# A change to a kernel

A Trainium2 kernel in raw Bass. Each change is traced through the code before it is run; then its result is given, and at the end why.

## The inputs

From the reference program:

~~~python
D_MODEL = 1024
BATCH = 1
SEQ = 512
DEPTH = 1
DEC_BATCH = 8
DEC_SEQ = 16
PAST_LEN = 512
CHUNK = 64
Q_BLOCK = 128
GDN_HEADS = 4
GDN_DK = 128
GDN_DV = 128
CONV_W = 4
DIFF_HEADS = 4
DIFF_DK = 64
DIFF_DV = 128
ROT_DIM = DIFF_DK // 4
ROPE_THETA = 500000.0
D_FF = 2816
EPS = 1e-6
GDN_QK = GDN_HEADS * GDN_DK
GDN_V = GDN_HEADS * GDN_DV
CONV_CH = 2 * GDN_QK + GDN_V
DIFF_QK = DIFF_HEADS * 2 * DIFF_DK
DIFF_V = DIFF_HEADS * DIFF_DV
MIX_WIDTH = GDN_V + DIFF_V
IN_SPLITS = [CONV_CH,
             CONV_CH + GDN_HEADS,
             CONV_CH + 2 * GDN_HEADS,
             CONV_CH + 2 * GDN_HEADS + GDN_V,
             CONV_CH + 2 * GDN_HEADS + GDN_V + DIFF_QK,
             CONV_CH + 2 * GDN_HEADS + GDN_V + 2 * DIFF_QK]
IN_COLS = IN_SPLITS[-1] + DIFF_V
kernel_name = 'hymba_gdn_diffattn_macaron_stream_step'
_drawn_inputs = setup_inputs
def setup_inputs(seed: int = 0) -> dict:
    key = jax.random.key(seed)
    ks = jax.random.split(key, 32)
    nrm = lambda i, shape, s: jax.random.normal(ks[i], shape, jnp.float32) * s
    dt = jnp.exp(jax.random.uniform(ks[9], (DEPTH, GDN_HEADS), jnp.float32, math.log(1e-3), math.log(1e-1)))
    return {
        'x_prompt': nrm(0, (BATCH, SEQ, D_MODEL), 1.0),
        'x_sample': nrm(1, (DEC_BATCH, DEC_SEQ, D_MODEL), 1.0),
        'cache_k': nrm(2, (DEPTH, DEC_BATCH, PAST_LEN, DIFF_HEADS, 2, DIFF_DK), 1.0),
        'cache_v': nrm(3, (DEPTH, DEC_BATCH, PAST_LEN, DIFF_HEADS, DIFF_DV), 1.0),
        'state_gdn': nrm(4, (DEPTH, DEC_BATCH, GDN_HEADS, GDN_DK, GDN_DV), 1.0),
        'state_conv': nrm(5, (DEPTH, DEC_BATCH, CONV_W - 1, CONV_CH), 1.0),
        'ffn1_norm': 1.0 + nrm(6, (DEPTH, D_MODEL), 0.02),
        'ffn1_w_gu': nrm(7, (DEPTH, D_MODEL, 2 * D_FF), D_MODEL ** -0.5),
        'ffn1_w_down': nrm(8, (DEPTH, D_FF, D_MODEL), D_FF ** -0.5),
        'mix_norm': 1.0 + nrm(10, (DEPTH, D_MODEL), 0.02),
        'w_in': nrm(11, (DEPTH, D_MODEL, IN_COLS), D_MODEL ** -0.5),
        'conv_w': nrm(12, (DEPTH, CONV_W, CONV_CH), CONV_W ** -0.5),
        'a_log': jnp.log(jax.random.uniform(ks[13], (DEPTH, GDN_HEADS), jnp.float32, 1.0, 16.0)),
        'dt_bias': dt + jnp.log(-jnp.expm1(-dt)),
        'gdn_out_norm': 1.0 + nrm(14, (DEPTH, GDN_DV), 0.02),
        'q_norm': 1.0 + nrm(15, (DEPTH, DIFF_DK), 0.02),
        'k_norm': 1.0 + nrm(16, (DEPTH, DIFF_DK), 0.02),
        'lambda_q': nrm(17, (DEPTH, 2, DIFF_DK), 0.1),
        'lambda_k': nrm(18, (DEPTH, 2, DIFF_DK), 0.1),
        'diff_out_norm': 1.0 + nrm(19, (DEPTH, DIFF_DV), 0.02),
        'w_out': nrm(20, (DEPTH, MIX_WIDTH, D_MODEL), MIX_WIDTH ** -0.5),
        'ffn2_norm': 1.0 + nrm(21, (DEPTH, D_MODEL), 0.02),
        'ffn2_w_gu': nrm(22, (DEPTH, D_MODEL, 2 * D_FF), D_MODEL ** -0.5),
        'ffn2_w_down': nrm(23, (DEPTH, D_FF, D_MODEL), D_FF ** -0.5),
    }
def setup_inputs(seed=0):
    import zlib
    import numpy as np
    out = dict(_drawn_inputs(seed))
    spreads = {}
    factors = {'ffn1_norm': 4.52,
     'gdn_out_norm': 8.0,
     'q_norm': 6.048,
     'lambda_q': 2.824,
     'lambda_k': 3.833,
     'diff_out_norm': 6.214,
     'ffn2_norm': 8.0}
    for name, (base, spread) in spreads.items():
        noise = np.random.default_rng([zlib.crc32(name.encode()), seed]).standard_normal(out[name].shape)
        drawn = base * np.exp(spread * noise) if base else spread * noise
        out[name] = __import__('jax').numpy.asarray(drawn.astype(out[name].dtype))
    for name, factor in factors.items():
        out[name] = (out[name] * factor).astype(out[name].dtype)
    return out
~~~

## The kernel

This version passes the check below. Parts that the changes do not touch are left out, as marked.

~~~python
import math
from contextlib import ExitStack
import numpy as np
import concourse.bass as bass
from concourse import mybir
F32 = mybir.dt.float32
F32R = mybir.dt.float32r
ALU = mybir.AluOpType
ACT = mybir.ActivationFunctionType
AX = mybir.AxisListType
P = 128
D = 1024
KT = D // P
PROMPT = 512
STREAMS, STEP = 8, 16
TOK = PROMPT + STREAMS * STEP
TT = TOK // P
# ... lines 18 to 20 left out
EPS = 1e-6
BANK = 512
ARENA = 16640
ARENA_END = 229368
IN_COLS = 3592
HEADS = 4
DK = 64
MAPS = 2
CONV_T = 12
# ... lines 30 to 43 left out
CONST, CONST_COLS = const_layout()
# ... lines 45 to 72 left out
        self.nc, self.at, self.end = nc, start, end
# ... lines 74 to 80 left out
def raw(t):
    return t.bitcast(F32)
def build(nc, io):
    ctx = ExitStack()
    sem = lambda name: ctx.enter_context(nc.semaphore(name))
    with ctx:
        keep = Region(nc, ARENA, ARENA_END)
        x_tok = keep.put("x_tok", [P, TT, D])
        h_at = keep.at
        hT_hi = keep.put("hT_hi", [P, KT, TOK], F32R)
        hT_lo = keep.put("hT_lo", [P, KT, TOK], F32R)
        h_end = keep.at
        gain_at = keep.at
        gain = keep.put("gain", [P, D])
        x_norm = keep.put("x_norm", [P, 2, D])
        sq_junk = keep.put("sq_junk", [P, D])
        scratch_end = keep.at
        stats = keep.put("stats", [P, 4, TT])
        consts = keep.put("consts", [P, CONST_COLS])
# ... lines 100 to 102 left out
        ident = const("ident")
# ... lines 104 to 127 left out
        wd[1][0] = nc.alloc_sbuf_tensor_at("wd10", [P, 2, BANK], F32, offset=over_ring.at) \
            if over_ring.at + 4096 <= ring_end else x_norm[:, 0, :].rearrange("p (a b) -> p a b", a=2)
# ... lines 130 to 136 stand in the diff
            def __init__(self, of, base):
                self.sem, self.base = of, base
            def __call__(self, n):
                return self.sem, self.base + n
        norm_sems = {n: sem(f"norm_{w}") for n, w in dict(
            sq="mean_square",
            var="inverse",
            rstd="root",
            xn="scaled",
# ... lines 146 to 152 stand in the diff
                self.sq, self.var, self.rstd, self.xn = (
                    Count(norm_sems[n], NORM_STEPS[n] * rounds) for n in ("sq", "var", "rstd", "xn"))
                self.tr, self.hi, self.lo = (
                    Count(norm_sems[n], NORM_STEPS[n] * r) for n in ("tr", "hi", "lo"))
        ffn_sems = {n: sem(f"ffn_{w}") for n, w in dict(
            hi="gate_up_hi", lo="gate_up_lo",
# ... lines 159 to 169 left out
        class Ffn:
            def __init__(self, r, norm):
# ... lines 172 to 174 left out
                (self.hi, self.lo, self.mm, self.silu, self.a, self.dhi, self.dlo, self.dmm,
                 self.out, self.res) = (Count(ffn_sems[n], FFN_STEPS[n] * r) for n in
# ... lines 177 to 241 stand in the diff
            return psum[b], psum[b + 1]
        def ffn_sync(sp, s, w_gu, w_down, before=None):
            gu = w_gu.rearrange("(k p) c -> p k c", p=P)
            def load(j, slot):
                for which in range(2):
                    sp.dma_start(raw_gu[:, slot, which],
                                 gu[:, :, bass.ds(which * FF + j * P, P)]).then_inc(s.w[slot].sem, 16)
# ... lines 249 to 257 left out
            with sp.Fori(1, FT // 2) as pair:
                j = 2 * pair
                for slot in range(2):
                    sp.wait_ge(*s.lo(2 * (j + slot) - 2))
# ... lines 262 to 272 left out
        def gu_split_act(act, s, j, slot):
            act.wait_ge(*s.w[slot](16 * (j - slot) + 32))
            for which in range(2):
                nc.scalar.activation(gu_hi[:, slot, which], raw_gu[:, slot, which],
                                     ACT.Copy).then_inc(s.hi.sem, 1)
        def gu_split_dve(dve, s, j, slot):
            for which in range(2):
                dve.wait_ge(*s.hi(2 * j + which + 1))
                nc.vector.tensor_tensor(gu_lo[:, slot, which], raw_gu[:, slot, which],
                                        raw(gu_hi[:, slot, which]), ALU.subtract)\
                    .then_inc(s.lo.sem, 1)
        def ffn_act(act, s):
# ... lines 285 to 307 left out
            act.wait_ge(*s.lo(2 * FT))
# ... lines 309 to 313 left out
            for half in range(2):
                for c, (a, b) in enumerate(CH):
# ... lines 316 to 329 left out
                    with act.Fori(a // 2, b // 2) as pair:
                        j = 2 * pair
# ... lines 332 to 338 stand in the diff
                for part in range(2):
                    dve.wait_ge(*s.silu(2 * j + part + 1))
                    nc.vector.tensor_tensor(aT[:, j, part * HALF:(part + 1) * HALF],
                                            silu_gate[:, slot, part * HALF:(part + 1) * HALF],
                                            u[part][:, 0:HALF], ALU.mult).then_inc(s.a.sem, 1)
            gu_split_dve(dve, s, 1, 1)
            hidden(0, 0)
            with dve.Fori(1, FT // 2) as pair:
                j = 2 * pair
                gu_split_dve(dve, s, j, 0)
                hidden(j - 1, 1)
                gu_split_dve(dve, s, j + 1, 1)
                hidden(j, 0)
            def down_split(half, c, j, slot):
                a, _ = CH[c]
                n = 2 * (half * FT + j)
                dve.wait_ge(*s.dhi(n + 1))
                nc.vector.tensor_tensor(a_lo[:, slot, :], aT[:, j, :], raw(a_hi[:, slot, :]),
                                        ALU.subtract).then_inc(s.dlo.sem, 1)
                dve.wait_ge(*s.dhi(n + 2))
                nc.vector.tensor_tensor(wd_lo[:, slot, :], wd[half][c][:, j - a, :],
                                        raw(wd_hi[:, slot, :]), ALU.subtract).then_inc(s.dlo.sem, 1)
            down_split(0, 0, 0, 0)
            hidden(FT - 1, 1)
            down_split(0, 0, 1, 1)
            for half in range(2):
                for c, (a, b) in enumerate(CH):
                    if half == 0 and c == 0:
                        continue
                    with dve.Fori(a // 2, b // 2) as pair:
                        j = 2 * pair
                        for slot in range(2):
                            down_split(half, c, j + slot, slot)
# ... lines 372 to 378 stand in the diff
            cols = x_tok[:, t, half * BANK:(half + 1) * BANK]
            nc.vector.scalar_tensor_tensor(cols, psum[(half * TT + t) % 8], 0.5, cols,
                                           ALU.mult, ALU.add).then_inc(s.res.sem, 1)
# ... lines 382 to 386 left out
        def ffn_pe(pe, s):
# ... lines 388 to 396 left out
            pe.wait_ge(*s.n.lo(2 * TT))
            for slot in range(2):
                pe.wait_ge(*s.lo(2 * slot + 2))
                gate_up(slot, slot)
            with pe.Fori(1, FT // 2) as pair:
                j = 2 * pair
                for slot in range(2):
                    pe.wait_ge(*s.lo(2 * (j + slot) + 2))
# ... lines 405 to 448 left out
        q_tok = mixm.put("q_tok", [P, TT, BANK])
# ... lines 450 to 478 left out
        Rm, nwT, u_sb, S_p = (g2.put(n, H4) for n in "Rm nwT u_sb S_p".split())
        tx_at = g2.at
        Tm, Xm = g2.put("Tm", H4), g2.put("Xm", H4)
# ... lines 482 to 487 left out
        qd_exp = [wide("qd_exp0", ge_at), wide("qd_exp1", tx_at)]
        S_s = [g2.put("S_s0", [P, STREAMS, P]), wide("S_s1", ARENA)]
        w_exp = [g2.put("w_exp0", [P, STREAMS, P]), wide("w_exp1", ARENA + 4096)]
# ... lines 491 to 501 left out
        V_c = [V_c, nc.alloc_sbuf_tensor_at("V_c1", [P, 4, BANK], F32, offset=v_at)]
        V_n = [a2.put("V_n0", [STEP, BANK]), a1.put("V_n1", [STEP, BANK])]
        p_at = a2.at
        pr = a2.put("pr", [P, 2, BANK])
        ps = nc.alloc_sbuf_tensor_at("ps", [P, PAST + STEP], F32, offset=p_at)
# ... lines 507 to 513 stand in the diff
        o_hi = wout.put("o_hi", [P, 2, BANK], F32R)
        o_lo = wout.put("o_lo", [P, 2, BANK], F32R)
        mn, on = Norm(1), Norm(2)
        N = {n: sem(n) for n in """
# ... lines 518 to 523 left out
            scaled pooled tr_scaled act_T kbT_ready diff decay_exp decay kk masked ct r0 t0 t0c x_mm
            x_copied level_mm level_upd w_mm nw u_mm u_copied o_mm o_copied S_ready S_stored
            exp_ready zero_exp u4_mm ue_ready o4_mm oc4 ss_ready gls
# ... lines 527 to 533 stand in the diff
        s_K = [sem(f"k_cache_loaded{i}") for i in range(2)]
        s_V = [sem(f"v_cache_loaded{i}") for i in range(2)]
        s_ss_in = [sem(f"stream_state_loaded{i}") for i in range(2)]
        s_ss_out = [sem(f"stream_state_stored{i}") for i in range(2)]
        x_mid = nc.dram_tensor("x_mid", [TOK, D], F32, kind="Internal").ap()
        w_in = io["w_in"][0].rearrange("(k p) c -> p k c", p=P)
        w_out = io["w_out"][0].rearrange("(k p) c -> p k c", p=P)
        V = nc.vector
# ... lines 542 to 548 left out
        def conv_sync(sp):
            rows = conv_rows[:]
            sp.wait_ge(*f1.res(2 * TT))
            sp.dma_start(rows[0:24, :], io["state_conv"][0].rearrange("b w c -> (b w) c"))\
                .then_inc(N["conv_rows_loaded"], 16)
            sp.dma_start(rows[24:28, :], io["conv_w"][0]).then_inc(N["conv_rows_loaded"], 16)
# ... lines 555 to 558 left out
            sp.wait_ge(*mn.lo(2 * TT))
            for dst, src in ((gdn_gain[:], io["gdn_out_norm"].to_broadcast([P, P])),
# ... lines 561 to 568 left out
                sp.dma_start(dst, src).then_inc(N["params_loaded"], 16)
            sp.dma_start(x_mid[0:PROMPT, :].rearrange("(t p) c -> p t c", p=P), x_tok[:, 0:4, :])\
                .then_inc(N["x_spilled"], 16)
            sp.dma_start(x_mid[PROMPT:TOK, :], x_tok[:, 4, :]).then_inc(N["x_spilled"], 16)
# ... lines 573 to 576 left out
                    load(j + slot, slot)
            sp.wait_ge(N["conv_lo"], CONV_T - 1)
# ... lines 579 to 586 stand in the diff
                sp.dma_start(raw_b[:, hg % 2],
                             w_in[:, 4 * kh:4 * kh + 4, Z_COL + BANK * g:Z_COL + BANK * (g + 1)])\
                    .then_inc(s_gw[hg % 2], 16)
            sp.wait_ge(N["qk_done"], 4)
            sp.wait_ge(N["group_evac"], 3 * TT)
            for name, dims, src in (("k", "(h m d)", k_tok), ("v", "(h d)", v_tok)):
                row = dims[1:-1]
                sp.dma_start(io[f"{name}_prompt"][0, 0].rearrange(f"(t p) {row} -> p t {dims}", p=P),
                             src[:, 0:4, :]).then_inc(N["kv_stored"], 16)
                sp.dma_start(io[f"{name}_sample"][0].rearrange(f"b s {row} -> (b s) {dims}"),
                             src[:, 4, :]).then_inc(N["kv_stored"], 16)
        def conv_act(act):
# ... lines 599 to 602 left out
            def pad(j, slot):
                act.wait_ge(N["conv_product"], j + 1)
                a, b = psum[2 * slot], psum[2 * slot + 1]
                x = xp[:, slot, :]
                for dst, src in ((x[:, 3:3 + HALF], a[:, 0:HALF]),
# ... lines 608 to 610 left out
                    nc.scalar.activation(dst, src, ACT.Copy).then_inc(N["conv_padded"], 1)
# ... lines 612 to 618 left out
            with act.Fori(1, CONV_T // 2) as pair:
                j = 2 * pair
                act.wait_ge(N["conv_product"], j - 1)
# ... lines 622 to 693 left out
        def conv_pe(pe):
# ... lines 695 to 699 left out
            def product(j, slot):
# ... lines 701 to 706 left out
                last.then_inc(N["conv_product"], 1)
            pe.wait_ge(*mn.lo(2 * TT))
# ... lines 709 to 717 left out
            pe.wait_ge(N["conv_lo"], CONV_T + 1)
            pe.wait_ge(N["conv_padded"], 3 * (CONV_T - 1))
            product(CONV_T, 0)
            pe.wait_ge(N["conv_sum"], 11 * CONV_T)
            for i in range(3):
                for c in range(4):
                    last = nc.tensor.transpose(psum[5 + i][0:27, c * P:(c + 1) * P],
                                               tail[:, 4 * i + c, :], ident)
                last.then_inc(N["tail_transposed"], 1)
        GROUPS = (1, 2, 3, 0)
        def group_act(act):
            def split(n):
# ... lines 730 to 735 stand in the diff
                m = i * TT + t
                if m < 2:
                    act.wait_ge(N["conv_sum"], 11 * CONV_T)
                else:
                    act.wait_ge(N["row_sums"], m - 1)
                act.wait_ge(N["group_evac"], m + 1)
                nc.scalar.activation(sq_rows[m % 2][:], (q_tok, k_tok)[i][:, t, :], ACT.Square)\
                    .then_inc(N["row_squares"], 1)
# ... lines 744 to 765 left out
        def evac(act, i, t):
            act.wait_ge(N["group_step"], (i + 1) * KT)
# ... lines 768 to 960 left out
        def gate_act(act):
# ... lines 962 to 972 left out
            for dst, src in ((G_EC, G_CUM), (G_ER, G_E), (G_ET, G_TOT)):
                nc.scalar.activation(gt(dst), gt(src), ACT.Exp).then_inc(N["gate_act"], 1)
# ... lines 975 to 992 left out
        LV = [7, 7, 7, 7, 4]
        CTB = [sum(LV[:t]) for t in range(TT + 1)]
        UPB = [sum(2 * (v - 1) - 1 for v in LV[:t]) for t in range(TT + 1)]
        XB = [sum(v - 1 for v in LV[:t]) for t in range(TT + 1)]
        b4 = lambda bank: psum[bank].rearrange("p (h d) -> p h d", d=P)
        hc = lambda h: slice(h * P, (h + 1) * P)
        def gdn_dve(dve, t):
# ... lines 1000 to 1003 left out
            V.tensor_tensor(Xm[:], k4, f(G_RK), ALU.mult).then_inc(N["scaled"], 1)
            V.tensor_tensor(CT[1][:], k4, f(G_KB), ALU.mult).then_inc(N["scaled"], 1)
# ... lines 1006 to 1011 stand in the diff
            dve.wait_ge(N["tr_scaled"], 5 * t + 5)
            V.tensor_tensor(ET[:], b4(6), f(G_CUM), ALU.subtract).then_inc(N["diff"], 1)
# ... lines 1014 to 1020 left out
            dve.wait_ge(N["kk"], 2 * t + 1)
            V.tensor_tensor(LT[:], b4(7), ET[:], ALU.mult).then_inc(N["masked"], 1)
            dve.wait_ge(N["kk"], 2 * t + 2)
            V.tensor_tensor(QKT[:], b4(5), ET[:], ALU.mult).then_inc(N["masked"], 1)
            yield
            dve.wait_ge(N["ct"], CTB[t] + 1)
            V.tensor_tensor(Rm[:], over(ident, HEADS), CT[0][:], ALU.subtract).then_inc(N["r0"], 1)
            yield
# ... lines 1029 to 1044 stand in the diff
            dve.wait_ge(N["u_mm"], t + 1)
            V.tensor_copy(u_sb[:], b4(5)).then_inc(N["u_copied"], 1)
# ... lines 1047 to 1049 left out
            for h in range(HEADS):
                V.scalar_tensor_tensor(S_p[:, h, :], S_p[:, h, :], gates[:, G_ET, t, h:h + 1],
                                       psum[7][:, hc(h)], ALU.mult, ALU.add)\
# ... lines 1053 to 1058 stand in the diff
            act.wait_ge(N["tr_scaled"], 5 * t + 3)
            nc.scalar.activation(qnT[:], b4(7), ACT.Copy).then_inc(N["act_T"], 1)
            act.wait_ge(N["tr_scaled"], 5 * t + 4)
            nc.scalar.activation(qdT[:], b4(5), ACT.Copy).then_inc(N["act_T"], 1)
            yield
            act.wait_ge(N["diff"], 2 * t + 2)
            if t == 4:
                nc.scalar.activation(gls[:], b4(6)[:, :, STEP - 1::STEP], ACT.Exp)\
                    .then_inc(N["gls"], 1)
# ... lines 1068 to 1074 stand in the diff
                act.wait_ge(N["x_mm"], XB[t] + l)
                nc.scalar.activation(Xm[:], b4(7), ACT.Copy).then_inc(N["x_copied"], 1)
                yield
                yield
            act.wait_ge(N["w_mm"], t + 1)
            nc.scalar.activation(nwT[:], b4(7), ACT.Copy, scale=-1.0).then_inc(N["nw"], 1)
            yield
            if t < 4:
                yield
                act.wait_ge(N["o_mm"], 2 * t + 1)
                nc.scalar.activation(tok[:, t, 0:4, :], b4(6), ACT.Copy).then_inc(N["o_copied"], 1)
                yield
        def gdn_pool(pool, t):
# ... lines 1088 to 1097 left out
            for i in range(LV[t]):
                if i == 2:
                    pool.wait_ge(N["r0"], t + 1)
                if i >= 3:
                    pool.wait_ge(N["x_mm"], XB[t] + i - 2)
# ... lines 1103 to 1108 stand in the diff
                    pe.wait_ge(N["o_copied"], t)
                if i == 2 and t:
                    pe.wait_ge(N["S_ready"], 4 * t + 1)
                for h in range(HEADS):
                    last = nc.tensor.transpose(psum[bank][:, hc(h)], src[:, h, :], ident)
# ... lines 1114 to 1131 left out
            last.then_inc(N["kk"], 1)
# ... lines 1133 to 1136 left out
            last.then_inc(N["kk"], 1)
            yield
            yield
            pe.wait_ge(N["r0"], t + 1)
# ... lines 1141 to 1144 left out
            last.then_inc(N["t0"], 1)
            yield
            n = LV[t] - 1
            for l in range(1, n + 1):
                pe.wait_ge(N["ct"], CTB[t] + l + 1)
# ... lines 1150 to 1169 stand in the diff
            pe.wait_ge(N["pooled"], 3 * t + 1)
            for h in range(HEADS):
                last = nc.tensor.matmul(psum[7][:, hc(h)], kbg[:, h, :], Rm[:, h, :], start=True,
                                        stop=True)
            last.then_inc(N["w_mm"], 1)
# ... lines 1175 to 1203 left out
        def streams_pool(pool):
            st = io["state_gdn"][0]
            def load(h):
                if h >= 2:
                    pool.wait_ge(s_ss_out[h % 2], 16 * (h // 2))
# ... lines 1209 to 1215 stand in the diff
                pool.dma_start(io["gdn_sample"][0][:, h].rearrange("b k v -> k b v"),
# ... lines 1217 to 1248 left out
        def streams_act(act):
            yield
            for h in range(HEADS):
                yield
                act.wait_ge(N["o4_mm"], h + 1)
                nc.scalar.activation(tok[:, 4, h, :], psum[6][:, hc(h)], ACT.Copy)\
# ... lines 1255 to 1265 stand in the diff
                dve.wait_ge(N["zero_exp"], 2 * s + 2)
                if h >= 2:
                    dve.wait_ge(N["o4_mm"], h - 1)
                V.tensor_copy(diag(w_exp[s]), nwT[:, h, :].rearrange("p (b s) -> p b s", s=STEP))\
# ... lines 1270 to 1274 left out
            for h in range(HEADS):
                S = S_s[h % 2]
# ... lines 1277 to 1279 left out
                V.tensor_copy(u_sb[:, h, :], psum[6][:, hc(h)]).then_inc(N["ue_ready"], 1)
# ... lines 1281 to 1288 left out
                for half in range(2):
                    part = S[:, 4 * half:4 * half + 4, :]
# ... lines 1291 to 1312 left out
                V.tensor_tensor(zt, zt, o, ALU.mult).then_inc(N["og_done"], 1)
# ... lines 1314 to 1543 left out
        def cache_act(act):
# ... lines 1545 to 1551 left out
            def probs(b):
# ... lines 1553 to 1555 left out
                nc.scalar.activation(ps[:], psum_flat[:, 0:PAST + STEP], ACT.Exp, bias=soft[:, 10:11],
                                     scale=DK ** -0.5, accum_out=soft[:, 11:12])\
# ... lines 1558 to 1586 left out
        def cache_dve(dve):
# ... lines 1588 to 1615 left out
            for b in range(STREAMS):
# ... lines 1617 to 1627 left out
                if b + 1 < STREAMS:
                    combine(b + 1)
                yield
        OUT_TILES = [range(0, 4), range(4, 5)]
        def diff_out_act(act, part):
# ... lines 1633 to 1642 stand in the diff
            nc.scalar.activation(gates[:, G_SSQ, a:b], gates[:, G_SSK, a:b], ACT.Sqrt)\
                .then_inc(N["od_act"], 1)
            for t in tiles:
                yield
        def diff_out_dve(dve, part):
            tiles = OUT_TILES[part]
            a, b = tiles[0], tiles[-1] + 1
            n = (0, 8)[part]
            g = lambda i: gates[:, i, a:b]
# ... lines 1652 to 1658 stand in the diff
            yield
            dve.wait_ge(N["od_act"], (5, 7)[part])
            link(dve, "od_chain", n + 4, V.tensor_scalar(g(G_E), g(G_SSQ), 1.0 - LAM_INIT, None,
                                                         ALU.mult))
            for t in tiles:
                o = q_tok[:, t, :].rearrange("p (h d) -> p h d", d=P)
                link(dve, "od_chain", n + 5 + t - a, V.tensor_tensor(
                    o, o, bc(gates[:, G_E, t, :], P), ALU.mult))
                V.tensor_tensor(o, o, over(diff_gain[:], HEADS), ALU.mult).then_inc(N["od_done"], 1)
                yield
        def wout_pool(pool):
            pool.wait_ge(N["og_done"], TT)
# ... lines 1671 to 1676 left out
            pool.dma_start(x_tok[:, 4, :], x_mid[PROMPT:TOK, :]).then_inc(N["x_back"], 16)
        def wout_sync(sp):
            sp.wait_ge(N["kt_mm"], 4 * STREAMS)
            sp.wait_ge(N["spv_mm"], STREAMS)
            sp.dma_start(raw_o[1][:], w_out[:, :, BANK:D]).then_inc(s_wo[1], 16)
# ... lines 1682 to 1698 stand in the diff
                if n == KT + 1:
# ... lines 1700 to 1715 stand in the diff
                    if k == 0 and half == 1 and (TT + t) % 8 < TT:
# ... lines 1717 to 1723 stand in the diff
        def attention_steps(eng, groups, heads, prompt, cache):
            yield from groups(eng)
# ... lines 1726 to 1739 left out
        def by_turns(attention, delta):
# ... lines 1741 to 1746 left out
            finish(delta)
        def finish(steps):
            for _ in steps:
                pass
# ... lines 1751 to 1762 stand in the diff
            conv_sync(sp)
            cache_sync(sp)
            wout_sync(sp)
            ffn_sync(sp, f2, io["ffn2_w_gu"][0], io["ffn2_w_down"][0], N["wo_res"])
            sp.wait_ge(*f2.res(2 * TT))
# ... lines 1768 to 1773 left out
        def _(pool):
            pool.wait_ge(N["tail_rows"], 3)
            pool.dma_start(io["conv_prompt"][0, 0], conv_out[0:3, :]).then_inc(N["tail_stored"], 16)
# ... lines 1777 to 1779 left out
            for t in range(TT):
                gdn_pool(pool, t)
                if t == 3:
                    pool.wait_ge(N["S_ready"], 17)
                    pool.dma_start(io["gdn_prompt"][0, 0].rearrange("h k v -> k h v"), S_p[:])\
                        .then_inc(N["S_stored"], 16)
            streams_pool(pool)
            wout_pool(pool)
# ... lines 1788 to 1794 stand in the diff
            conv_act(act)
# ... lines 1796 to 1825 stand in the diff
            pe.wait_ge(s_const, 16)
            norm_pe(pe, f1.n)
            ffn_pe(pe, f1)
            norm_pe(pe, mn)
# ... lines 1830 to 1837 stand in the diff
INPUTS = """x_prompt x_sample cache_k cache_v state_gdn state_conv ffn1_norm ffn1_w_gu ffn1_w_down
    mix_norm w_in conv_w a_log dt_bias gdn_out_norm q_norm k_norm lambda_q lambda_k diff_out_norm
    w_out ffn2_norm ffn2_w_gu ffn2_w_down""".split()
OUTPUTS = {
    "y_prompt": (1, PROMPT, D), "y_sample": (STREAMS, STEP, D),
# ... lines 1843 to 1847 left out
def kernel(**inputs):
# ... lines 1849 to 1851 left out
    arrays, io = {}, {}
    consts, rotary = constants()
    for name, a in [(n, inputs[n]) for n in INPUTS] + [("consts", consts), ("rotary", rotary)]:
        a = np.ascontiguousarray(a)
        arrays[name] = a
        io[name] = nc.dram_tensor(name, a.shape, mybir.dt.from_np(a.dtype), kind="ExternalInput").ap()
    for name, shape in OUTPUTS.items():
        io[name] = nc.dram_tensor(name, shape, F32, kind="ExternalOutput").ap()
# ... lines 1860 to 1862 left out
~~~

## The check

Each version is built for the chip and then run in the instruction-level simulator with its race detector on. The run must end, and the outputs must be finite and agree with the reference within bounds. A version can fail by a data race, a semaphore race, a deadlock, NaN or inf, wrong values, a read of memory that it has not written, or a refusal by the build. The simulator fills memory that was never written with NaN and refuses most reads of bytes that still belong to an earlier tile.

## Change 1, to the kernel above

~~~diff
--- before.py
+++ after.py
@@ -130,7 +130,7 @@
         psum_all = ctx.enter_context(nc.psum_tensor("psum_all", [P, 8, BANK], F32))
         psum = [psum_all[:, i, :] for i in range(8)]
         s_const = sem("const_loaded")
-        s_x = sem("x_loaded")
+        s_x = [sem(f"x_loaded{i}") for i in range(4)]
         s_gain = [sem(f"gain_loaded{i}") for i in range(3)]
         s_y = sem("y_stored")
         class Count:
@@ -146,7 +146,7 @@
             tr="transposed",
             hi="hi",
             lo="lo").items()}
-        NORM_STEPS = dict(sq=TT, var=2, rstd=1, xn=TT, tr=2 * TT, hi=2 * TT, lo=2 * TT)
+        NORM_STEPS = dict(sq=TT, var=2 * TT, rstd=TT, xn=TT, tr=2 * TT, hi=2 * TT, lo=2 * TT)
         class Norm:
             def __init__(self, r):
                 rounds = r - (r == 3)
@@ -177,65 +177,93 @@
                                         "hi lo mm silu a dhi dlo dmm out res".split())
         f1, f2 = Ffn(0, Norm(0)), Ffn(1, Norm(3))
         def norm_act(act, s, x_ready, ahead=lambda act: None):
-            for t in range(TT):
+            def square(t):
                 x_ready(act, t)
                 if t:
                     act.wait_ge(*s.sq(t))
                 nc.scalar.activation(sq_junk[:], x_tok[:, t, :], ACT.Square,
                                      accum_out=stats[:, 0, t:t + 1]).then_inc(s.sq.sem, 1)
-            act.wait_ge(*s.var(2))
-            nc.scalar.activation(stats[:, 2, :], stats[:, 1, :], ACT.Sqrt).then_inc(s.rstd.sem, 1)
+            def root(t):
+                act.wait_ge(*s.var(2 * t + 2))
+                nc.scalar.activation(stats[:, 2, t:t + 1], stats[:, 1, t:t + 1], ACT.Sqrt)\
+                    .then_inc(s.rstd.sem, 1)
+            square(0)
+            square(1)
+            root(0)
+            square(2)
+            root(1)
+            square(3)
+            root(2)
+            split_act(act, s, 0, 2)
+            square(4)
+            root(3)
+            split_act(act, s, 2, 4)
+            root(4)
             ahead(act)
-            split_act(act, s)
-        def split_act(act, s):
-            for n in range(2 * TT):
+            split_act(act, s, 4, 2 * TT)
+        def split_act(act, s, first, end):
+            for n in range(first, end):
                 t, half = n // 2, n % 2
                 act.wait_ge(*s.tr(n + 1))
                 nc.scalar.activation(
                     hT_hi[:, 4 * half:4 * half + 4, t * P:(t + 1) * P],
                     psum[n % 4].rearrange("p (k c) -> p k c", k=4), ACT.Copy).then_inc(s.hi.sem, 1)
-        def norm_dve(dve, s, ahead=lambda dve: None):
-            dve.wait_ge(*s.sq(TT))
-            nc.vector.tensor_scalar(stats[:, 3, :], stats[:, 0, :], 1.0 / D, EPS, ALU.mult,
-                                    ALU.add).then_inc(s.var.sem, 1)
-            dve.wait_ge(*s.var(1))
-            nc.vector.reciprocal(stats[:, 1, :], stats[:, 3, :]).then_inc(s.var.sem, 1)
-            dve.wait_ge(*s.rstd(1))
+        def norm_dve(dve, s, gain_ready, residual=lambda t: None, ahead=lambda dve: None):
+            def inverse(t):
+                dve.wait_ge(*s.sq(t + 1))
+                nc.vector.tensor_scalar(stats[:, 3, t:t + 1], stats[:, 0, t:t + 1], 1.0 / D, EPS,
+                                        ALU.mult, ALU.add).then_inc(s.var.sem, 1)
+                dve.wait_ge(*s.var(2 * t + 1))
+                nc.vector.reciprocal(stats[:, 1, t:t + 1], stats[:, 3, t:t + 1])\
+                    .then_inc(s.var.sem, 1)
             def scale(t):
+                dve.wait_ge(*s.rstd(t + 1))
                 if t >= 2:
                     dve.wait_ge(*s.tr(2 * (t - 1)))
                 nc.vector.scalar_tensor_tensor(x_norm[:, t % 2, :], x_tok[:, t, :],
                                                stats[:, 2, t:t + 1], gain[:], ALU.mult,
                                                ALU.mult).then_inc(s.xn.sem, 1)
+            residual(0)
+            residual(1)
+            inverse(0)
+            residual(2)
+            inverse(1)
+            dve.wait_ge(gain_ready, 16)
             scale(0)
-            for t in range(TT):
-                if t + 1 < TT:
-                    scale(t + 1)
-                if t == 2:
-                    ahead(dve)
-                split_dve(dve, s, t)
+            residual(3)
+            inverse(2)
+            scale(1)
+            residual(4)
+            split_dve(dve, s, 0)
+            inverse(3)
+            scale(2)
+            split_dve(dve, s, 1)
+            inverse(4)
+            scale(3)
+            ahead(dve)
+            split_dve(dve, s, 2)
+            scale(4)
+            split_dve(dve, s, 3)
+            split_dve(dve, s, 4)
         def split_dve(dve, s, t):
-            if True:
-                for half in range(2):
-                    n = 2 * t + half
-                    dve.wait_ge(*s.hi(n + 1))
-                    cols = (slice(None), slice(4 * half, 4 * half + 4), slice(t * P, (t + 1) * P))
-                    nc.vector.tensor_tensor(
-                        hT_lo[cols], psum[n % 4].rearrange("p (k c) -> p k c", k=4),
-                        raw(hT_hi[cols]), ALU.subtract).then_inc(s.lo.sem, 1)
-        def norm_pe(pe, s, src=lambda t, c: x_norm[:, t % 2, c:c + P], ready=None):
+            for half in range(2):
+                n = 2 * t + half
+                dve.wait_ge(*s.hi(n + 1))
+                cols = (slice(None), slice(4 * half, 4 * half + 4), slice(t * P, (t + 1) * P))
+                nc.vector.tensor_tensor(
+                    hT_lo[cols], psum[n % 4].rearrange("p (k c) -> p k c", k=4),
+                    raw(hT_hi[cols]), ALU.subtract).then_inc(s.lo.sem, 1)
+        def norm_pe(pe, s):
             for n in range(2 * TT):
                 t, half = n // 2, n % 2
-                if ready is not None:
-                    ready(pe, t, half)
-                elif half == 0:
+                if half == 0:
                     pe.wait_ge(*s.xn(t + 1))
                 if n >= 4:
                     pe.wait_ge(*s.lo(n - 3))
                 for k in range(4):
                     c = (4 * half + k) * P
                     last = nc.tensor.transpose(psum[n % 4][:, k * P:(k + 1) * P],
-                                               src(t, c), ident)
+                                               x_norm[:, t % 2, c:c + P], ident)
                 last.then_inc(s.tr.sem, 1)
         def bank_pair(which, slot):
             b = 4 * slot + 2 * which
@@ -332,7 +360,7 @@
                         for slot in range(2):
                             act.wait_ge(*s.dmm(half * (FT - 1) + j + slot - 1))
                             down_split(half, c, j + slot, slot)
-        def ffn_dve(dve, s):
+        def ffn_dve(dve, s, finish=True):
             def hidden(j, slot):
                 dve.wait_ge(*s.mm(2 * j + 2))
                 u = bank_pair(1, slot)
@@ -372,7 +400,7 @@
                     if half == 1 and c == 0:
                         for t in range(TT):
                             residual(dve, s, 0, t)
-            for t in range(TT):
+            for t in range(TT if finish else 0):
                 residual(dve, s, 1, t)
         def residual(dve, s, half, t):
             dve.wait_ge(*s.out(half * TT + t + 1))
@@ -507,7 +535,8 @@
         Cm = nc.alloc_sbuf_tensor_at("Cm", [P, P], F32, offset=p_at + 3072)
         pT = a1.put("pT", [P, BANK])
         pTn = a2.put("pTn", [STEP, P])
-        od_sq = nc.alloc_sbuf_tensor_at("od_sq", [P, TT, BANK], F32, offset=h_at)
+        od_sq = nc.alloc_sbuf_tensor_at("od_sq", [P, 4, BANK], F32, offset=h_at)
+        od_sq4 = nc.alloc_sbuf_tensor_at("od_sq4", [P, 1, BANK], F32, offset=d_at)
         raw_o = [nc.alloc_sbuf_tensor_at(f"raw_o{i}", [P, KT, BANK], F32, offset=at)
                  for i, at in enumerate((tok_at, k_at))]
         wout = Region(nc, d_end - 8192, d_end)
@@ -527,7 +556,7 @@
             og_chain og_act og_done
             qbd_zero qkT_mm qkT_copied sc_mm nmax probs pcomb p_tr p_copied pv_mm pv_copied att_chain
             kt_mm kt_copied ssc_mm s_nmax s_probs s_comb sp_mm sp_copied spv_mm
-            od_chain od_act od_done wo_hi wo_lo wo_step wo_res
+            od_chain od_act od_done wo_hi wo_lo wo_step wo_out wo_res
             """.split()}
         s_cvw = [sem(f"conv_loaded{i}") for i in range(2)]
         s_gw = [sem(f"group_loaded{i}") for i in range(2)]
@@ -579,8 +608,9 @@
             load(CONV_T, 0)
             for hg in range(8):
                 g, kh = GROUPS[hg // 2], hg % 2
-                if hg < 2:
+                if hg == 0:
                     sp.wait_ge(N["conv_lo"], CONV_T + 1)
+                elif hg == 1:
                     sp.wait_ge(N["conv_product"], CONV_T + 1)
                 else:
                     sp.wait_ge(N["group_lo"], 4 * (hg - 1))
@@ -730,6 +760,8 @@
                 act.wait_ge(s_gw[n // 4 % 2], 16 * (n // 8 + 1))
                 if n >= 2:
                     act.wait_ge(N["group_step"], n - 1)
+                else:
+                    act.wait_ge(N["conv_product"], CONV_T + 1)
                 nc.scalar.activation(b_hi[:, n % 2], raw_b[:, n // 4 % 2, n % 4], ACT.Copy)\
                     .then_inc(N["group_hi"], 1)
             def square(i, t):
@@ -1006,6 +1038,7 @@
             V.tensor_tensor(CT[0][:], q4, f(G_RQ), ALU.mult).then_inc(N["scaled"], 1)
             V.tensor_tensor(qd[:], q4, f(G_QD), ALU.mult).then_inc(N["scaled"], 1)
             V.tensor_copy(gbc[:], f(G_G)).then_inc(N["scaled"], 1)
+            yield
             dve.wait_ge(N["tr_scaled"], 5 * t + 2)
             V.tensor_copy(kbT[:], b4(6)).then_inc(N["kbT_ready"], 1)
             yield
@@ -1029,16 +1062,20 @@
             yield
             n = LV[t] - 1
             for l in range(1, n + 1):
+                u = UPB[t] + 2 * (l - 1)
+                if l > 1:
+                    dve.wait_ge(N["t0"], XB[t] + l)
+                    V.tensor_copy(Rm[:], b4(6)).then_inc(N["level_upd"], 1)
                 yield
                 dve.wait_ge(N["level_mm"], XB[t] + l)
                 if l == 1:
                     dve.wait_ge(N["t0c"], t + 1)
-                    dve.wait_ge(N["r0"], t + 1)
                 else:
-                    dve.wait_ge(N["level_upd"], UPB[t] + 2 * (l - 1))
+                    dve.wait_ge(N["level_upd"], u)
                 if l < n:
                     V.tensor_tensor(Tm[:], Tm[:], b4(5), ALU.subtract).then_inc(N["level_upd"], 1)
-                V.tensor_tensor(Rm[:], Rm[:], b4(6), ALU.subtract).then_inc(N["level_upd"], 1)
+                else:
+                    V.tensor_tensor(Rm[:], Rm[:], b4(6), ALU.subtract).then_inc(N["level_upd"], 1)
                 yield
             yield
         def gdn_state_dve(dve, t):
@@ -1053,6 +1090,7 @@
                     .then_inc(N["S_ready"], 1)
             yield
         def gdn_act(act, t):
+            yield
             act.wait_ge(N["tr_scaled"], 5 * t + 1)
             nc.scalar.activation(knT[:], b4(5), ACT.Copy).then_inc(N["act_T"], 1)
             yield
@@ -1068,7 +1106,7 @@
             nc.scalar.activation(ET[:], ET[:], ACT.Exp).then_inc(N["decay_exp"], 1)
             yield
             yield
-            act.wait_ge(N["t0"], t + 1)
+            act.wait_ge(N["t0"], XB[t] + 1)
             nc.scalar.activation(Tm[:], b4(6), ACT.Copy).then_inc(N["t0c"], 1)
             yield
             for l in range(1, LV[t]):
@@ -1103,6 +1141,7 @@
                 nc.gpsimd.tensor_tensor(CT[i % 2][:], LT[:], over(const(f"lvl{LEVELS[i]}"), HEADS),
                                         ALU.mult).then_inc(N["ct"], 1)
         def gdn_pe(pe, t):
+            yield
             for i, (src, bank) in enumerate(((Xm, 5), (CT[1], 6), (CT[0], 7))):
                 pe.wait_ge(N["scaled"], 5 * t + i + 1)
                 if i == 1 and t:
@@ -1150,20 +1189,26 @@
                 if l == 1:
                     pe.wait_ge(N["t0c"], t + 1)
                 else:
-                    pe.wait_ge(N["level_upd"], UPB[t] + 2 * (l - 1))
+                    pe.wait_ge(N["level_upd"], UPB[t] + 2 * (l - 1) - 1)
                 for h in range(HEADS):
                     last = nc.tensor.matmul(psum[7][:, hc(h)], CT[l % 2][:, h, :], Tm[:, h, :],
                                             start=True, stop=True)
                 last.then_inc(N["x_mm"], 1)
+                if l > 1:
+                    for h in range(HEADS):
+                        last = nc.tensor.transpose(psum[6][:, hc(h)], Tm[:, h, :], ident)
+                    last.then_inc(N["t0"], 1)
                 yield
                 pe.wait_ge(N["x_copied"], XB[t] + l)
-                if l < n:
-                    for h in range(HEADS):
-                        nc.tensor.matmul(psum[5][:, hc(h)], Rm[:, h, :], Xm[:, h, :], start=True,
-                                         stop=True)
+                if l > 1:
+                    pe.wait_ge(N["level_upd"], UPB[t] + 2 * (l - 1))
                 for h in range(HEADS):
-                    last = nc.tensor.matmul(psum[6][:, hc(h)], Xm[:, h, :], Rm[:, h, :], start=True,
-                                            stop=True)
+                    if l < n:
+                        last = nc.tensor.matmul(psum[5][:, hc(h)], Rm[:, h, :], Xm[:, h, :],
+                                                start=True, stop=True)
+                    else:
+                        last = nc.tensor.matmul(psum[6][:, hc(h)], Xm[:, h, :], Rm[:, h, :],
+                                                start=True, stop=True)
                 last.then_inc(N["level_mm"], 1)
                 yield
             pe.wait_ge(N["level_upd"], UPB[t + 1])
@@ -1209,7 +1254,10 @@
                 pool.dma_start(S_s[h % 2][:], st[:, h].rearrange("b k v -> k b v"))\
                     .then_inc(s_ss_in[h % 2], 16)
             load(0)
-            pool.wait_ge(N["kk"], 10)
+            pool.wait_ge(N["w_mm"], 5)
+            for s in range(2):
+                nc.gpsimd.memset(w_exp[s][:], 0.0).then_inc(N["zero_exp"], 1)
+                nc.gpsimd.memset(qd_exp[s][:], 0.0).then_inc(N["zero_exp"], 1)
             load(1)
             for h in range(HEADS):
                 pool.wait_ge(N["ss_ready"], 3 * h + 3)
@@ -1255,11 +1303,6 @@
                     .then_inc(N["oc4"], 1)
                 yield
         def streams_dve(dve):
-            dve.wait_ge(N["level_upd"], UPB[5])
-            dve.wait_ge(N["w_mm"], 5)
-            for s in range(2):
-                V.memset(w_exp[s][:], 0.0).then_inc(N["zero_exp"], 1)
-                V.memset(qd_exp[s][:], 0.0).then_inc(N["zero_exp"], 1)
             dve.wait_ge(N["nw"], 5)
             def expand(h):
                 s = h % 2
@@ -1633,10 +1676,9 @@
             tiles = OUT_TILES[part]
             a, b = tiles[0], tiles[-1] + 1
             act.wait_ge(N["pv_copied"], (16, 17)[part])
-            if part:
-                act.wait_ge(N["spv_mm"], STREAMS)
             for t in tiles:
-                nc.scalar.activation(od_sq[:, t, :], q_tok[:, t, :], ACT.Square)\
+                nc.scalar.activation((od_sq, od_sq4)[part][:, t - a, :], q_tok[:, t, :],
+                                     ACT.Square)\
                     .then_inc(N["od_act"], 1)
             yield
             act.wait_ge(N["od_chain"], (3, 3 + 4 + 4)[part])
@@ -1652,7 +1694,7 @@
             dve.wait_ge(N["od_act"], (4, 6)[part])
             link(dve, "od_chain", n + 1, V.tensor_reduce(
                 g(G_RQ).rearrange("p t h -> p (t h)"),
-                od_sq[:, a:b].rearrange("p t (h d) -> p (t h) d", d=P), AX.X, ALU.add))
+                (od_sq, od_sq4)[part][:].rearrange("p t (h d) -> p (t h) d", d=P), AX.X, ALU.add))
             link(dve, "od_chain", n + 2, V.tensor_scalar(g(G_RK), g(G_RQ), 1.0 / P, EPS, ALU.mult,
                                                          ALU.add))
             V.reciprocal(g(G_SSK), g(G_RK)).then_inc(N["od_chain"], 1)
@@ -1682,17 +1724,53 @@
             sp.wait_ge(N["od_done"], TT)
             sp.wait_ge(N["og_done"], TT)
             sp.dma_start(gain[:], io["ffn2_norm"].to_broadcast([P, D])).then_inc(s_gain[2], 16)
+        BEHIND = {0: range(TT, TT + 3), 1: range(TT + 3, 2 * TT)}
+        def out_bank(n):
+            return n if n < TT else TT + (n - TT) % 3
+        def out_hT(which, n):
+            half, t = n // TT, n % TT
+            return which[:, 4 * half:4 * half + 4, t * P:(t + 1) * P]
+        def out_pe(pe, n):
+            half, t = n // TT, n % TT
+            pe.wait_ge(N["od_done" if half else "og_done"], t + 1)
+            if n == TT - 1:
+                pe.wait_ge(N["pv_copied"], 17)
+            if n >= TT + 3:
+                pe.wait_ge(*on.lo(n - 2))
+            for k in range(4):
+                last = nc.tensor.transpose(psum[out_bank(n)][:, hc(k)],
+                                           (z, q_tok)[half][:, t, hc(k)], ident)
+            last.then_inc(on.tr.sem, 1)
+        def out_act(act, n):
+            act.wait_ge(*on.tr(n + 1))
+            nc.scalar.activation(out_hT(hT_hi, n), b4(out_bank(n)), ACT.Copy).then_inc(on.hi.sem, 1)
+        def out_dve(dve, n):
+            dve.wait_ge(*on.hi(n + 1))
+            V.tensor_tensor(out_hT(hT_lo, n), b4(out_bank(n)), raw(out_hT(hT_hi, n)),
+                            ALU.subtract).then_inc(on.lo.sem, 1)
         def wout_act(act):
+            for n in range(TT):
+                out_act(act, n)
             for n in range(2 * KT):
                 half, k = n // KT, n % KT
+                if n == 2:
+                    finish(diff_out_act(act, 1))
+                for m in BEHIND.get(n - 2, ()):
+                    out_act(act, m)
                 act.wait_ge(s_wo[half], 16)
                 if n >= 2:
                     act.wait_ge(N["wo_step"], n - 1)
                 nc.scalar.activation(o_hi[:, n % 2], raw_o[half][:, k, :], ACT.Copy)\
                     .then_inc(N["wo_hi"], 1)
         def wout_dve(dve):
+            for n in range(TT):
+                out_dve(dve, n)
             for n in range(2 * KT):
                 half, k = n // KT, n % KT
+                if n == 2:
+                    finish(diff_out_dve(dve, 1))
+                for m in BEHIND.get(n - 2, ()):
+                    out_dve(dve, m)
                 dve.wait_ge(N["wo_hi"], n + 1)
                 V.tensor_tensor(o_lo[:, n % 2], raw_o[half][:, k, :], raw(o_hi[:, n % 2]),
                                 ALU.subtract).then_inc(N["wo_lo"], 1)
@@ -1700,16 +1778,22 @@
                     dve.wait_ge(N["x_back"], 32)
                     for t in range(TT):
                         wout_residual(dve, 0, t)
-            for t in range(TT):
-                wout_residual(dve, 1, t)
         def wout_residual(dve, half, t):
-            dve.wait_ge(N["wo_step"], (half + 1) * KT)
+            if half == 0:
+                dve.wait_ge(N["wo_step"], KT)
+            else:
+                dve.wait_ge(N["wo_out"], t + 1)
             cols = x_tok[:, t, half * BANK:(half + 1) * BANK]
             V.tensor_tensor(cols, psum[(half * TT + t) % 8], cols, ALU.add).then_inc(N["wo_res"], 1)
         def wout_pe(pe):
-            pe.wait_ge(*on.lo(2 * TT))
+            for n in range(TT):
+                out_pe(pe, n)
             for n in range(2 * KT):
                 half, k = n // KT, n % KT
+                if n == 0:
+                    pe.wait_ge(*on.lo(TT))
+                elif n == KT // 2:
+                    pe.wait_ge(*on.lo(2 * TT))
                 pe.wait_ge(N["wo_lo"], n + 1)
                 for t in range(TT):
                     c = slice(t * P, (t + 1) * P)
@@ -1717,7 +1801,12 @@
                         pe.wait_ge(N["wo_res"], (TT + t) % 8 + 1)
                     last = three(psum[(half * TT + t) % 8], hT_hi[:, k, c], hT_lo[:, k, c],
                                  o_hi[:, n % 2], o_lo[:, n % 2], k == 0, k == KT - 1)
-                last.then_inc(N["wo_step"], 1)
+                    if n == 2 * KT - 1:
+                        last.then_inc(N["wo_out"], 1)
+                if n < 2 * KT - 1:
+                    last.then_inc(N["wo_step"], 1)
+                for m in BEHIND.get(n, ()):
+                    out_pe(pe, m)
         s_wo = [sem(f"w_out_loaded{i}") for i in range(2)]
         psum_flat = psum_all[:].rearrange("p b c -> p (b c)")
         gls = small.put("stream_decay", [P, HEADS, STREAMS])
@@ -1751,12 +1840,14 @@
         block = ctx.enter_context(nc.Block())
         @block.sync
         def _(sp):
-            sp.dma_start(x_tok[:, 0:4, :], io["x_prompt"][0].rearrange("(t p) c -> p t c", p=P))\
-                .then_inc(s_x, 16)
+            x_in = io["x_prompt"][0].rearrange("(t p) c -> p t c", p=P)
+            sp.dma_start(x_tok[:, 0, :], x_in[:, 0, :]).then_inc(s_x[0], 16)
+            sp.dma_start(x_tok[:, 1:3, :], x_in[:, 1:3, :]).then_inc(s_x[1], 16)
+            sp.dma_start(gain[:], io["ffn1_norm"].to_broadcast([P, D])).then_inc(s_gain[0], 16)
+            sp.dma_start(x_tok[:, 3, :], x_in[:, 3, :]).then_inc(s_x[2], 16)
+            sp.dma_start(consts[:], io["consts"]).then_inc(s_const, 16)
             sp.dma_start(x_tok[:, 4, :], io["x_sample"].rearrange("b s c -> (b s) c"))\
-                .then_inc(s_x, 16)
-            sp.dma_start(consts[:], io["consts"]).then_inc(s_const, 16)
-            sp.dma_start(gain[:], io["ffn1_norm"].to_broadcast([P, D])).then_inc(s_gain[0], 16)
+                .then_inc(s_x[3], 16)
             ffn_sync(sp, f1, io["ffn1_w_gu"][0], io["ffn1_w_down"][0])
             sp.wait_ge(*f1.mm(2 * FT))
             sp.dma_start(gain[:], io["mix_norm"].to_broadcast([P, D])).then_inc(s_gain[1], 16)
@@ -1788,7 +1879,7 @@
             pool.wait_ge(N["tail_stored"], 32)
         @block.scalar
         def _(act):
-            norm_act(act, f1.n, lambda e, t: e.wait_ge(s_x, 32) if t == 0 else None,
+            norm_act(act, f1.n, lambda e, t: e.wait_ge(s_x[(0, 1, 1, 2, 3)[t]], 16),
                      lambda e: gu_split_act(e, f1, 0, 0))
             ffn_act(act, f1)
             norm_act(act, mn, lambda e, t: e.wait_ge(*f1.res(6 + t)))
@@ -1796,30 +1887,23 @@
             by_turns(attention_steps(act, group_act, qkT_act, att_act, cache_act),
                      delta_steps(act, tok_act, gate_act, gdn_act, None, streams_act,
                                  gdn_out_act, diff_out_act))
-            finish(diff_out_act(act, 1))
-            split_act(act, on)
             wout_act(act)
             norm_act(act, f2.n, lambda e, t: e.wait_ge(N["wo_res"], 6 + t),
                      lambda e: gu_split_act(e, f2, 0, 0))
             ffn_act(act, f2)
         @block.vector
         def _(dve):
-            dve.wait_ge(s_gain[0], 16)
-            norm_dve(dve, f1.n, lambda e: gu_split_dve(e, f1, 0, 0))
-            ffn_dve(dve, f1)
-            dve.wait_ge(s_gain[1], 16)
-            norm_dve(dve, mn)
+            norm_dve(dve, f1.n, s_gain[0], ahead=lambda e: gu_split_dve(e, f1, 0, 0))
+            ffn_dve(dve, f1, finish=False)
+            norm_dve(dve, mn, s_gain[1], lambda t: residual(dve, f1, 1, t))
             dve.wait_ge(*mn.lo(2 * TT))
             conv_dve(dve)
             by_turns(attention_steps(dve, group_dve, qkT_dve, att_dve, cache_dve),
                      delta_steps(dve, tok_dve, gate_dve, gdn_dve, gdn_state_dve, streams_dve,
                                  gdn_out_dve, diff_out_dve))
-            finish(diff_out_dve(dve, 1))
-            for t in range(TT):
-                split_dve(dve, on, t)
             wout_dve(dve)
-            dve.wait_ge(s_gain[2], 16)
-            norm_dve(dve, f2.n, lambda e: gu_split_dve(e, f2, 0, 0))
+            norm_dve(dve, f2.n, s_gain[2], lambda t: wout_residual(dve, 1, t),
+                     lambda e: gu_split_dve(e, f2, 0, 0))
             ffn_dve(dve, f2)
         @block.tensor
         def _(pe):
@@ -1830,8 +1914,6 @@
             conv_pe(pe)
             by_turns(attention_steps(pe, group_pe, qkT_pe, att_pe, cache_pe),
                      delta_steps(pe, tok_pe, gate_pe, gdn_pe, gdn_state_pe, streams_pe))
-            norm_pe(pe, on, lambda t, c: (z if c < BANK else q_tok)[:, t, c % BANK:c % BANK + P],
-                    lambda e, t, half: e.wait_ge(N["od_done" if half else "og_done"], t + 1))
             wout_pe(pe)
             norm_pe(pe, f2.n)
             ffn_pe(pe, f2)
~~~

### Trace

Step 1. Hunks in order.
- `s_x` becomes four semaphores.
- `NORM_STEPS` var goes from 2 to 10 and rstd from 1 to 5.
- `norm_act` and `norm_dve` are interleaved per token tile. They touch `stats` columns, `x_norm`, PSUM banks 0 to 3, and the sq, var, rstd, xn, tr, hi and lo counts. Residuals move inside `norm_dve`, and `norm_pe` loses `src` and `ready`.
- `ffn_dve(finish=False)` leaves out the half-1 residuals.
- `od_sq` shrinks and `od_sq4` is added at `d_at`. `wo_out` is added.
- Waits before the `raw_b` loads and before the `b_hi` writes change.
- The delta generators gain yields. `Rm` is now a transpose of `Tm` through bank 6, with t0 and level_upd recounted.
- Memsets of `w_exp` and `qd_exp` move to GpSimd.
- The output projection gets `out_pe`, `out_act`, `out_dve` and `BEHIND`. Half-1 residuals move to the last norm.
- Input loads are split, and the engine programs are rewired.

Step 2. Norm counts. TT = 640/128 = 5. Per round: var gets two increments per tile, 10 in all; rstd gets 5; sq and xn get 5 each. `rounds = r - (r == 3)` gives bases 0, 1 and 2 rounds for f1.n, mn and f2.n, and `on` never uses these four. `root(t)` waits var 2t+2, `inverse(t)` waits sq t+1, and `scale(t)` waits rstd t+1. The constants agree.

Step 3. Can ACT and DVE deadlock in the new order? ACT runs sq0, sq1, root0, sq2, root1, sq3, root2, split n=0,1, sq4, root3, split n=2,3, root4. DVE runs res0, res1, inv0, res2, inv1, scale0, res3, inv2, scale1, res4, split0, inv3, scale2 and so on.
- inv0 needs sq0, which needs res0: done.
- sq2 needs res2, which follows inv0 and needs nothing of ACT's later work.
- split_dve(0) needs hi 2, issued after root2, which needs inv2, already issued.
- sq4 needs res4, before split0. scale(2) waits tr 2, from PE after xn 1. PE at n=4 waits lo 1, from split0.
- scale(3) waits tr 4, from PE n=2,3 after xn 2; scale(4) waits tr 6.
No cycle appears.

Step 4. First norm inputs. Squares wait `s_x[(0, 1, 1, 2, 3)[t]]` at 16, one DMA each, so no increment is shared between loads. The `x_tok` reads in `scale(t)` follow rstd t+1, which follows the square of t. Gain is awaited once before `scale(0)`. The identity is covered by `pe.wait_ge(s_const, 16)`. For f1.n, `residual` is the empty default, so this round touches PSUM only through the transposes.

Step 5. The second norm, mn, moves real PSUM reads inside. Who owns each bank? `residual` reads `psum[(half * TT + t) % 8]`. For half 1: t=0 bank 5, t=1 bank 6, t=2 bank 7, t=3 bank 8%8 = 0, t=4 bank 1. `norm_pe` writes `psum[n % 4]`: n=0 bank 0, n=1 bank 1, n=2 bank 2, n=3 bank 3. So banks 0 and 1 carry down-projection sums that residual(3) and residual(4) must still add.

Step 6. What holds PE back from bank 0? At n=0, t=0, half=0 the code runs `pe.wait_ge(*s.xn(t + 1))`, that is xn 1, and `if n >= 4` does not apply. xn 1 is posted by `scale(0)`. On DVE the printed order is
`scale(0)`, `residual(3)`, `inverse(2)`, `scale(1)`, `residual(4)`.
So the semaphore PE waits for is raised before DVE issues the bank 0 read. In the old text all five residuals ran in `ffn_dve`, ahead of `norm_dve`, and xn 1 covered them. Nothing in `norm_pe` waits for `s.res`. n=1 writes bank 1 with no further wait, while residual(4) reads it even later.

Step 7. Could another wait order it? The end of `ffn_pe` is left out, so a wait on res there cannot be excluded from the print. The same arrangement returns in the last norm, where PE's side is printed in full. `wout_pe` ends with the n=15 matmuls, `wo_out` and no final wait on wo_res; its only wo_res wait is for k==0, half 1, `(TT + t) % 8 + 1`, at most 2, which frees banks for half 1. Then `norm_pe(pe, f2.n)` writes bank 0 after xn 1. DVE's `wout_residual(dve, 1, 3)` reads `psum[(5 + 3) % 8]` = bank 0, after `scale(0)`. The read is unordered with the transposes.

Step 8. Is it also a clash in time? `scale(0)` completes and raises xn; DVE goes straight to residual(3), a 512-column PSUM read, while PE starts four transposes into bank 0. The Trainium skill's PSUM page says TensorE writing and VectorE reading one bank × quadrant at once raises a collision, with wrong data read. The transposes also overwrite the sums. `x_tok` tile 3 would then be wrong as well, but the unordered pair exists on every schedule.

Step 9. Delta levels. level_upd per tile: l=1 gives one (`Tm`), each later level gives copy plus one, total 1+2(n-1) = 2n-1 = `UPB` step. t0 gives 1+(n-1) = n = `XB` step. At l=2 PE waits level_upd 1 and transposes `Tm` into bank 6, whose last reader was t0c, already awaited. DVE copies `Rm` after t0 XB+2, having awaited level_mm of l=1. At l=3 bank 6 was read by the copy counted before the awaited 3. This part holds.

Step 10. Output projection. `out_pe` n=0..4 uses banks 0 to 4; n=5..7 banks 5 to 7; n=8,9 banks 5 and 6 after lo 6 and 7. Half-1 t=0..2 matmuls reuse banks 5 to 7 only after `on.lo(2 * TT)` at n=4. PE's n=8 and 9 wait lo from DVE's n=2 block, which follows wo_lo 2 and od_done from part 1; no cycle. tr, hi and lo receive 10 per round, as the bases expect. The last n=15 posts wo_out per tile, so `wout_residual(1, t)` finds t+1.

Step 11. Memset move: zero_exp still reaches 4, and `w_mm` 5 precedes it. The addresses behind `d_at` and parts of the stream layout are left out, so the lifetime of `od_sq4` remains open. It comes later than the finding.

Step 12. Ranking: the earliest fault is expected in mn, residual(3) against the n=0 transposes on bank 0, with residual(4) on bank 1 behind it. The same pair in the last norm is fully shown by printed lines. No deadlock is met earlier, and the detector should report an unordered PE write against a DVE read before values are compared.

Verdict before the run: it fails with a data race (chance of passing: 4 in 100).

### Result

The version failed with a data race.

~~~text
PsumBankConflict: PSUM bank conflict (core 0): PE WRITE(psum_all) and the earlier DVE READ(psum_all) both use PSUM bank 0, partitions 0-31, and nothing orders them: the earlier instruction is DVE instruction #215 and engine PE is only synchronized with DVE instructions through #214.
Prior Instruction I-2738 : DVE TensorScalarPtr wait:S[ffn_down_product]>=9 out=[dt.float32@x_tok_49_set+3584:[[5120, 128], [1, 512]]] in=[dt.float32@psum_all_set:[[4096, 128], [1, 512]], 0.5, dt.float32@x_tok_49_set+3584:[[5120, 128], [1, 512]]] op0=AluOpType.mult reverse0=False op1=AluOpType.add reverse1=False apply_transpose=False is_tensor_scalar_addr=False is_scalar_tensor_tensor=True is_tensor_tensor_scan=False negate_second_output=False  update:S[ffn_residual]++1
Current Instruction I-5359 :  PE Matmult wait:S[norm_scaled]>=6 out=[dt.float32@psum_all_set:[[4096, 128], [1, 128]]] in=[dt.float32@consts_56_set:[[1930, 128], [1, 128]], dt.float32@x_norm_53_set:[[2048, 128], [1, 128]]] start_tensor_calc=True stop_tensor_calc=True is_transpose=True tile_size=(128, 128) tile_position=(0, 0) 
~~~

## Trying a fix

Step 6 found this: PE's transpose waits norm_scaled>=6, mn's xn 1. DVE #215 waits ffn_down_product>=9, writes x_tok+3584 (3·1024+512) and is residual(3), after scale(0) at #214. Bank 1 and the final norm need the same cure.

~~~diff
--- before.py
+++ after.py
@@ -254,9 +254,11 @@
                     hT_lo[cols], psum[n % 4].rearrange("p (k c) -> p k c", k=4),
                     raw(hT_hi[cols]), ALU.subtract).then_inc(s.lo.sem, 1)
-        def norm_pe(pe, s):
+        def norm_pe(pe, s, bank_free=lambda n: None):
             for n in range(2 * TT):
                 t, half = n // 2, n % 2
                 if half == 0:
                     pe.wait_ge(*s.xn(t + 1))
+                if n < 2:
+                    bank_free(n)
                 if n >= 4:
                     pe.wait_ge(*s.lo(n - 3))
@@ -1911,10 +1913,10 @@
             norm_pe(pe, f1.n)
             ffn_pe(pe, f1)
-            norm_pe(pe, mn)
+            norm_pe(pe, mn, lambda n: pe.wait_ge(*f1.res(2 * TT - 1 + n)))
             conv_pe(pe)
             by_turns(attention_steps(pe, group_pe, qkT_pe, att_pe, cache_pe),
                      delta_steps(pe, tok_pe, gate_pe, gdn_pe, gdn_state_pe, streams_pe))
             wout_pe(pe)
-            norm_pe(pe, f2.n)
+            norm_pe(pe, f2.n, lambda n: pe.wait_ge(N["wo_res"], 2 * TT - 1 + n))
             ffn_pe(pe, f2)
 INPUTS = """x_prompt x_sample cache_k cache_v state_gdn state_conv ffn1_norm ffn1_w_gu ffn1_w_down
~~~

PE now waits for residual counts 9 and 10 before it overwrites banks 0 and 1, in mn and in f2.n. DVE reaches residual(4) without needing a transpose, so no wait cycle arises. The tenth increment follows the ninth on DVE, so the wait for 9 is safe. No space or increment changes. The main risk is a hidden fault in the moved memsets, the od_sq4 overlay or the earlier raw_b load, whose address lines are partly left out. Chance of passing: 70 in 100.

The patched version passed the check.

The run confirms that counts 9 and 10 of the residual semaphores order both bank reads without a deadlock; no chip ran the patched version. The patch cures the fault. It gives up part of the overlap: the first transposes into banks 0 and 1 now wait for the residuals that read them. The waits for `mn` and for the last norm were checked together, so neither is proven alone.

## Why change 1 failed

Two engines that use one PSUM bank and quadrant need an order between them, in the message and on the Trainium skill's PSUM page alike. A semaphore posted by `scale(0)` orders only the DVE work up to `scale(0)`. In the kernel before change 1, `ffn_dve` issued all five half-1 residuals ahead of `norm_dve`, so the same wait covered them.

A chip is exposed as well, to a collision error and misread data, and the transpose can overwrite the sum before it is read.

The trace in hindsight. The forecast of a data race was right. Step 6 decided it, on the banks of step 5. Step 7 left open a residual wait in the unseen end of `ffn_pe`; the message settles that none orders this pair. The same pair in the last norm, read there from printed lines, was not reached in the failing version. Step 11 left the bytes behind `d_at` open because the layout is not printed; the patched version keeps `od_sq4` and the Pool memsets, and the check finds no fault in them.

To carry over. When reads of PSUM accumulators are moved behind an instruction whose semaphore releases another engine's writes, list the bank of each moved read against the banks those writes use, and check that every shared one is ordered before the write, by that release or by another wait.
